# A change to a kernel

A Trainium2 kernel in raw Bass for eight cores. Each change is traced through the code before it is run; then its result is given, and at the end why.

## The inputs

From the reference program:

~~~python
D_MODEL = 1024
BATCH = 1
SEQ = 2048
DEPTH = 1
CHUNK = 64
N_MIXERS = 4
EXPAND = 2
D_INNER = EXPAND * D_MODEL
EPS = 1e-6
CONV_K = 31
FOX_HEAD_DIM = 128
FOX_HEADS = D_INNER // FOX_HEAD_DIM
QUERY_BLOCK = 128
GLA_HEADS = 4
GLA_KEY_DIM = D_INNER // 2
GLA_DK = GLA_KEY_DIM // GLA_HEADS
GLA_DV = D_INNER // GLA_HEADS
GLA_GATE_RANK = 16
GLA_GATE_NORM = 16.0
LRU_CONV_K = 4
LRU_BLOCKS = 16
LRU_BLOCK_W = D_INNER // LRU_BLOCKS
LRU_C = 8.0
kernel_name = "hybrid_interleaved_conv_fox_gla_rglru"
_drawn_inputs = setup_inputs
def setup_inputs(seed: int = 0) -> dict:
    key = jax.random.key(seed)
    ks = iter(jax.random.split(key, 40))
    f32 = jnp.float32
    def nrm(shape, scale):
        return jax.random.normal(next(ks), shape, f32) * scale
    def gain(shape):
        return 1.0 + nrm(shape, 0.01)
    n0, n1, n2, n3 = _count(0), _count(1), _count(2), _count(3)
    E, D = D_INNER, D_MODEL
    a0 = jax.random.uniform(next(ks), (n3, E), f32, 0.9, 0.999)
    s = a0 ** (1.0 / LRU_C)
    lam = jnp.log(s) - jnp.log1p(-s)
    return {
        "x": nrm((BATCH, SEQ, D), 1.0),
        "norm_g": gain((DEPTH, D)),
        "final_g": gain((D,)),
        "conv_w_in": nrm((n0, D, 3 * E), D ** -0.5),
        "conv_w_dw": nrm((n0, CONV_K, E), CONV_K ** -0.5),
        "conv_b_dw": nrm((n0, E), 0.02),
        "conv_ln_g": gain((n0, E)),
        "conv_ln_b": nrm((n0, E), 0.02),
        "conv_w_out": nrm((n0, E, D), E ** -0.5),
        "fox_w_in": nrm((n1, D, 4 * E + FOX_HEADS), D ** -0.5),
        "fox_b_f": 2.0 + nrm((n1, FOX_HEADS), 0.5),
        "fox_w_out": nrm((n1, E, D), E ** -0.5),
        "gla_w_in": nrm((n2, D, 2 * GLA_KEY_DIM + 2 * E), D ** -0.5),
        "gla_w_g1": nrm((n2, D, GLA_GATE_RANK), D ** -0.5),
        "gla_w_g2": nrm((n2, GLA_GATE_RANK, GLA_KEY_DIM), GLA_GATE_RANK ** -0.5),
        "gla_b_g": nrm((n2, GLA_KEY_DIM), 0.02),
        "gla_gn_g": gain((n2, GLA_DV)),
        "gla_w_out": nrm((n2, E, D), E ** -0.5),
        "lru_w_in": nrm((n3, D, 2 * E), D ** -0.5),
        "lru_w_conv": nrm((n3, LRU_CONV_K, E), LRU_CONV_K ** -0.5),
        "lru_b_conv": nrm((n3, E), 0.02),
        "lru_w_a": nrm((n3, LRU_BLOCKS, LRU_BLOCK_W, LRU_BLOCK_W), LRU_BLOCK_W ** -0.5),
        "lru_b_a": nrm((n3, E), 0.02),
        "lru_w_x": nrm((n3, LRU_BLOCKS, LRU_BLOCK_W, LRU_BLOCK_W), LRU_BLOCK_W ** -0.5),
        "lru_b_x": nrm((n3, E), 0.02),
        "lru_lam": lam,
        "lru_w_out": nrm((n3, E, D), E ** -0.5),
    }
def setup_inputs(seed=0):
    import zlib
    import numpy as np
    out = dict(_drawn_inputs(seed))
    spreads = {}
    factors = {'norm_g': 24.663,
     'final_g': 200.0,
     'conv_b_dw': 46.43,
     'conv_ln_g': 200.0,
     'conv_ln_b': 129.333}
    for name, (base, spread) in spreads.items():
        noise = np.random.default_rng([zlib.crc32(name.encode()), seed]).standard_normal(out[name].shape)
        drawn = base * np.exp(spread * noise) if base else spread * noise
        out[name] = __import__('jax').numpy.asarray(drawn.astype(out[name].dtype))
    for name, factor in factors.items():
        out[name] = (out[name] * factor).astype(out[name].dtype)
    return out
~~~

## The kernel

This version passes the check below.

~~~python
from contextlib import ExitStack
import concourse.bass as bass
from concourse import mybir
CORES = 8
P = 128
SEQ = 2048
D = 1024
E = 2048
TAPS = 31
EPS = 1e-6
BLOCKS = E // P
PAIRS = BLOCKS // 2
KD = D // P
TOK = SEQ // CORES
TILES = TOK // P
PAD = 32
T = PAD + TOK
FIRST = PAD - (TAPS - 1)
X_PIECES = 4
KX = KD // X_PIECES
XC = 96
X_COLS = T // XC
BANK = 512
PART_A, PART_B, PART_G = 0, 1, 2
GATES_AFTER_PAIR = (0, 1, 1, 1, 1, 1, 1, 1)
FULL_CHUNKS = (0,)
FULL_GATES = tuple(range(6, 16))
ACT_TAPS = 8
DVE_TAPS = TAPS - ACT_TAPS
ADDS = ACT_TAPS // 2
ACT_STEP, DVE_STEP = 3.9, 3.5
LOOK = 5
RAW, SPLIT, PROD, PACC, SQ, UBANKS = 6, 7, 4, 6, 4, 4
DVE_LO = tuple(range(5))
SHIFT_PAIRS = 2
CENTER_PAIRS = 3
MERGE_AT = 8
Y_GROUPS = [(0, 1), (1, 2)] + [(c, c + 2) for c in range(2, BLOCKS, 2)]
LAST_K = 4
def chunk_order():
    order, gates = [], iter(range(BLOCKS))
    for p in range(PAIRS):
        for blk in (2 * p, 2 * p + 1):
            order += [(PART_B, blk), (PART_A, blk)]
        order += [(PART_G, next(gates)) for _ in range(GATES_AFTER_PAIR[p])]
    return order + [(PART_G, blk) for blk in gates]
ORDER = chunk_order()
N_IN = len(ORDER)
N_ALL = N_IN + BLOCKS
AT = {chunk: i for i, chunk in enumerate(ORDER)}
FULL = [i < N_IN and (i in FULL_CHUNKS or ORDER[i][0] == PART_G and ORDER[i][1] in FULL_GATES) for i in range(N_ALL)]
RAW_GATES = sum(GATES_AFTER_PAIR[:PAIRS - 1])
def nth_split(i):
    return i - sum(FULL[:i])
SPLIT_CHUNKS = [i for i in range(N_ALL) if not FULL[i]]
EARLY = SPLIT_CHUNKS[nth_split(N_IN) + SPLIT - 1] + 1
def lo_on_dve(i):
    return i in DVE_LO
def nth_lo(i):
    return sum(lo_on_dve(j) == lo_on_dve(i) for j in SPLIT_CHUNKS if j < i)
def lo_slot_use(i):
    n = nth_split(i)
    return sum(not lo_on_dve(j) and (nth_split(j) - n) % SPLIT == 0 for j in SPLIT_CHUNKS if j < i) + 1
TAP, MERGE, CENTER = "tap", "merge", "center"
def conv_order():
    order = []
    for p in range(PAIRS):
        for n in range(2 * DVE_TAPS):
            order.append((TAP, p, n // 2, n % 2))
            if p and n == MERGE_AT:
                order += [(MERGE, p - 1, 0, side) for side in range(2)]
            if p == CENTER_PAIRS and n > MERGE_AT and (n - MERGE_AT) % 3 == 0 and (n - MERGE_AT) // 3 <= CENTER_PAIRS:
                order.append((CENTER, (n - MERGE_AT) // 3 - 1, 0, 0))
    return order + [(MERGE, PAIRS - 1, 0, side) for side in range(2)]
CONV = conv_order()
CONV_AT = {step: n for n, step in enumerate(CONV)}
def paced(count, budget, ready, fixed, cost):
    done, until, left = 0, [], 0.0
    for step in range(N_IN):
        left = min(left, 0.0) + budget - fixed(step)
        while done < count and left > 0 and ready(done) <= step:
            done, left = done + 1, left - cost
        until.append(done)
    return until
def split_next(step):
    return not FULL[step + LOOK] and lo_on_dve(step + LOOK)
ACT_UNTIL = paced(2 * ACT_TAPS * PAIRS, ACT_STEP, lambda n: AT[PART_A, 2 * (n // (2 * ACT_TAPS)) + 1] + 2,
                  lambda i: 1.90 * (not FULL[i + LOOK]) + 0.28 * (ORDER[i][0] != PART_A), 0.41)
def adds_ready(products):
    done = 0
    while done < 2 * ADDS * PAIRS:
        p, j, side = done // (2 * ADDS), done % (2 * ADDS) // 2 + 1, done % 2
        if 2 * ACT_TAPS * p + 4 * min(j, ADDS - 1) + 2 * side + 2 > products:
            break
        done += 1
    return done
def dve_ready(n):
    what, p, _, _ = CONV[n]
    if what == MERGE:
        return next((i + 2 for i in range(N_IN) if ACT_UNTIL[i] >= 2 * ACT_TAPS * (p + 1)), N_IN)
    return AT[PART_A, 2 * p + 1] + 1
DVE_UNTIL = paced(len(CONV), DVE_STEP, dve_ready,
                  lambda i: 1.14 * split_next(i) + 0.37 * (ORDER[i][0] == PART_A), 0.40)
def step_of(n):
    return next((i for i in range(N_IN) if DVE_UNTIL[i] > n), N_IN)
def centered_at(p):
    return CONV_AT[(CENTER, p, 0, 0) if p < CENTER_PAIRS else (MERGE, p, 0, 1)]
SHIFT_STEP = step_of(CONV_AT[MERGE, SHIFT_PAIRS - 1, 0, 1]) + 1
SQUARE_STEP = [max(step_of(centered_at(p)) + 1, step_of(centered_at(0)) + 1 + p) for p in range(PAIRS)]
SUM_STEP = [step + 1 for step in SQUARE_STEP]
assert SHIFT_STEP + 2 <= step_of(CONV_AT[TAP, CENTER_PAIRS, 0, 0]) < N_IN
def conv_block_kernel(nc, xT, x_rows, ident_in, vec_in, w_dw, final_g, w_in, w_out, out):
    f32, f32r = mybir.dt.float32, mybir.dt.float32r
    ALU, ACT = mybir.AluOpType, mybir.ActivationFunctionType
    ctx = ExitStack()
    with ctx:
        base = 16512
        used = [base]
        def place(name, cols, dtype, at=None):
            if at is None:
                at = used[0]
                used[0] = at + 4 * cols
            return nc.alloc_sbuf_tensor_at(name, [P, cols], dtype, offset=at)
        act_at = used[0]
        x_sb = place("x_sb", KD * T, f32)
        h = place("h", KD * T, f32)
        h_hi = place("h_hi", KD * T, f32r)
        h_lo = place("h_lo", KD * T, f32r)
        w_raw = place("w_raw", RAW * D, f32)
        w_hi = place("w_hi", SPLIT * D, f32r)
        w_lo = place("w_lo", SPLIT * D, f32r)
        v_at = used[0]
        v = place("v", BLOCKS * T, f32)
        sig = place("sig", 2 * T, f32)
        prod_at = used[0]
        prod = place("prod", PROD * 2 * TOK, f32)
        pacc = place("pacc", PACC * 2 * TOK, f32)
        c_at = used[0]
        conv = place("conv", BLOCKS * TOK, f32)
        gate = place("gate", BLOCKS * TOK, f32)
        ident = place("ident", P, f32)
        wdw = place("wdw", BLOCKS * TAPS, f32)
        vec = place("vec", 3 * BLOCKS + KD, f32)
        ones = place("ones", P, f32)
        ones_e = place("ones_e", P, f32)
        ones_s = place("ones_s", P, f32)
        shift = place("shift", TOK, f32)
        msq = place("msq", TOK, f32)
        diag = place("diag", X_COLS * XC, f32)
        stat = place("stat", 64, f32)
        assert used[0] <= 229344, used[0]
        x_sq = place("x_sq", KD * T, f32, c_at)
        x_sum = place("x_sum", T, f32, prod_at)
        y_hi = place("y_hi", BLOCKS * TOK, f32r, act_at)
        y_lo = place("y_lo", BLOCKS * TOK, f32r, act_at + 4 * BLOCKS * TOK)
        rows = place("rows", TILES * D, f32, v_at)
        fin_g = place("fin_g", D, f32, v_at + 4 * TILES * D)
        sq = place("sq", SQ * 2 * TOK, f32)
        var_bc = place("var_bc", TOK, f32)
        assert used[0] <= 229344, used[0]
        bdw, lng, lnb, nrm = vec[:, 0:16], vec[:, 16:32], vec[:, 32:48], vec[:, 48:56]
        half4, x_eps, x_r = stat[:, 0:4], stat[0:XC, 4:4 + X_COLS], stat[0:XC, 8:8 + X_COLS]
        v_var, v_eps, v_r = stat[:, 24:24 + TILES], stat[:, 12:12 + TILES], stat[:, 14:14 + TILES]
        row_ss, row_eps, row_r = stat[:, 16:20], stat[:, 20:22], stat[:, 22:24]
        u = [ctx.enter_context(nc.psum_tensor(f"u{n}", [P, BANK], f32)) for n in range(UBANKS)]
        acc = [ctx.enter_context(nc.psum_tensor(f"acc{n}", [P, BANK], f32)) for n in range(2)]
        bc_ps = ctx.enter_context(nc.psum_tensor("bc_ps", [P, BANK], f32))
        col_ps = ctx.enter_context(nc.psum_tensor("col_ps", [P, BANK], f32))
        def part(t, n, size):
            return t[:, n * size:(n + 1) * size]
        def hk(t, k, lo=FIRST):
            return t[:, k * T + lo:(k + 1) * T]
        def stationary(t, i, k):
            at = (nth_split(i) % SPLIT) * D + k * P
            return t[:, at:at + P]
        def tap(c, k):
            return v[:, c * T + FIRST + k:c * T + FIRST + k + TOK]
        def weight(c, k):
            return wdw[:, c * TAPS + k:c * TAPS + k + 1]
        def blocks_in(t, g):
            lo, hi = Y_GROUPS[g]
            return t[:, lo * TOK:hi * TOK]
        def blocks_of(t):
            return t.rearrange("p (c t) -> p c t", t=TOK)
        def over(ps, n):
            return ps.unsqueeze(1).broadcast_to([P, n, TOK])
        def sem(name):
            return ctx.enter_context(nc.semaphore(name))
        vec_in_sem, ident_loaded, wdw_in, fin_in = sem("vec_in"), sem("ident_in"), sem("wdw_in"), sem("fin_in")
        x_in = [sem(f"x_in{n}") for n in range(X_PIECES)]
        w_in_sem = [sem(f"w_in{n}") for n in range(RAW)]
        rows_in, rows_out = [sem(f"rows_in{n}") for n in range(TILES)], sem("rows_out")
        const_set, x_squared, x_added, x_col = sem("const_set"), sem("x_squared"), sem("x_added"), sem("x_col")
        x_eps_set, x_rstd, x_diag, x_bc = sem("x_eps_set"), sem("x_rstd"), sem("x_diag"), sem("x_bc")
        x_gained, h_set, h_hi_set, h_lo_set = sem("x_gained"), sem("h_set"), sem("h_hi_set"), sem("h_lo_set")
        hi_set, neg_set, lo_set, mm_done = sem("hi_set"), sem("neg_set"), sem("lo_set"), sem("mm_done")
        lo_added = [sem(f"lo_added{n}") for n in range(SPLIT)]
        sig_ready, v_ready, gate_ready, raw_silu = sem("sig_ready"), sem("v_ready"), sem("gate_ready"), sem("raw_silu")
        prod_ready, pool_added, tap_done = sem("prod_ready"), sem("pool_added"), sem("tap_done")
        conv_done, shift_bc, shift_set, centered = sem("conv_done"), sem("shift_bc"), sem("shift_set"), sem("centered")
        squared, square_used, mean_sq = sem("squared"), sem("square_used"), sem("mean_sq")
        var_set, var_col = sem("var_set"), sem("var_col")
        v_eps_set, v_rstd, v_diag, v_bc = sem("v_eps_set"), sem("v_rstd"), sem("v_diag"), sem("v_bc")
        mean_off, scaled, swished, gated = sem("mean_off"), sem("scaled"), sem("swished"), sem("gated")
        y_hi_set, y_lo_set, out_done = sem("y_hi_set"), sem("y_lo_set"), sem("out_done")
        fin_scaled, summed, row_sq = sem("fin_scaled"), sem("summed"), sem("row_sq")
        row_eps_set, row_rstd, row_done = sem("row_eps_set"), sem("row_rstd"), sem("row_done")
        def wait_loaded(eng, i):
            eng.wait_ge(w_in_sem[i % RAW], 16 * (i // RAW + 1))
        def wait_lo(eng, i):
            if lo_on_dve(i):
                eng.wait_ge(lo_set, nth_lo(i) + 1)
            else:
                eng.wait_ge(lo_added[nth_split(i) % SPLIT], 16 * lo_slot_use(i))
        def wait_used(eng, i):
            eng.wait_ge(mm_done, i + 1)
        def wait_drained(eng, i):
            kind, blk = ORDER[i]
            eng.wait_ge({PART_A: v_ready, PART_B: sig_ready, PART_G: gate_ready}[kind], blk + 1)
        def free_split_slot(eng, i):
            n = nth_split(i)
            if n >= SPLIT:
                wait_used(eng, SPLIT_CHUNKS[n - SPLIT])
        def adds_through(p, j, side):
            return 2 * ADDS * p + 2 * (j - 1) + side + 1
        def taps_through(p, j, side):
            return 2 * DVE_TAPS * p + 2 * j + side + 1
        def wait_centered(eng, p):
            if p < CENTER_PAIRS:
                eng.wait_ge(centered, p + 1)
            else:
                eng.wait_ge(conv_done, 2 * p + 2)
        def source(i):
            if i < N_IN:
                kind, blk = ORDER[i]
                return w_in[kind * BLOCKS + blk]
            return w_out[i - N_IN]
        def wait_raw_free(eng, i):
            if FULL[i]:
                wait_used(eng, i)
            elif lo_on_dve(i):
                eng.wait_ge(lo_set, nth_lo(i) + 1)
            else:
                eng.wait_ge(neg_set, nth_lo(i) + 1)
        block = ctx.enter_context(nc.Block())
        @block.sync
        def _(sp):
            def load_w(i):
                if i >= RAW:
                    wait_raw_free(sp, i - RAW)
                sp.dma_start(part(w_raw, i % RAW, D), source(i)).then_inc(w_in_sem[i % RAW], 16)
            sp.dma_start(vec[:, :], vec_in).then_inc(vec_in_sem, 16)
            for n in range(X_PIECES):
                sp.dma_start(part(x_sb, n, KX * T), xT[n]).then_inc(x_in[n], 16)
            load_w(0)
            sp.dma_start(ident[:, :], ident_in).then_inc(ident_loaded, 16)
            load_w(1)
            sp.dma_start(wdw[:, :], w_dw).then_inc(wdw_in, 16)
            for i in range(2, N_ALL - LAST_K):
                load_w(i)
            sp.wait_ge(conv_done, BLOCKS)
            sp.dma_start(fin_g[:, :], final_g.partition_broadcast(P)).then_inc(fin_in, 16)
            for t in range(TILES):
                sp.dma_start(part(rows, t, D), x_rows[t * P:(t + 1) * P, :]).then_inc(rows_in[t], 16)
            for i in range(N_ALL - LAST_K, N_ALL):
                load_w(i)
            for t in range(TILES):
                for b in range(2):
                    sp.wait_ge(row_done, 2 * t + b + 1)
                    sp.dma_start(out[t * P:(t + 1) * P, b * BANK:(b + 1) * BANK],
                                 part(rows, 2 * t + b, BANK)).then_inc(rows_out, 16)
            sp.wait_ge(rows_out, 2 * TILES * 16)
        @block.scalar
        def _(act):
            def make_hi(i):
                if FULL[i]:
                    return
                wait_loaded(act, i)
                free_split_slot(act, i)
                nc.scalar.activation(part(w_hi, nth_split(i) % SPLIT, D), part(w_raw, i % RAW, D), ACT.Copy)\
                  .then_inc(hi_set, 1)
                if not lo_on_dve(i):
                    nc.scalar.activation(part(w_lo, nth_split(i) % SPLIT, D), part(w_raw, i % RAW, D), ACT.Copy,
                                         scale=-1.0).then_inc(neg_set, 1)
            def drain(i):
                kind, blk = ORDER[i]
                if kind == PART_A:
                    return
                act.wait_ge(mm_done, i + 1)
                if kind == PART_B:
                    if blk >= 2:
                        act.wait_ge(v_ready, blk - 1)
                    nc.scalar.activation(part(sig, blk % 2, T)[:, FIRST:T], u[i % UBANKS][:, FIRST:T], ACT.Sigmoid)\
                      .then_inc(sig_ready, 1)
                else:
                    nc.scalar.activation(part(gate, blk, TOK), u[i % UBANKS][:, 0:TOK],
                                         ACT.Copy if blk < RAW_GATES else ACT.Silu).then_inc(gate_ready, 1)
            def products(lo, hi):
                for r in range(lo, hi):
                    p, n = r // (2 * ACT_TAPS), r % (2 * ACT_TAPS)
                    j, s, side = n // 4, n % 4 // 2, n % 2
                    c, k = 2 * p + s, 2 * j + side
                    if k == 0:
                        act.wait_ge(v_ready, c + 1)
                        if c >= PACC:
                            act.wait_ge(conv_done, c - PACC + 1)
                    if j == 0:
                        dst = part(pacc, c % PACC, 2 * TOK)
                    else:
                        fill = 2 * (ADDS - 1) * p + 2 * (j - 1) + s
                        if side == 0 and fill >= PROD:
                            p0, n0 = (fill - PROD) // (2 * (ADDS - 1)), (fill - PROD) % (2 * (ADDS - 1))
                            act.wait_ge(pool_added, adds_through(p0, n0 // 2 + 1, n0 % 2))
                        dst = part(prod, fill % PROD, 2 * TOK)
                    dst = dst[:, side * TOK:(side + 1) * TOK]
                    if k == 0:
                        nc.scalar.activation(dst, tap(c, k), ACT.Identity, scale=weight(c, k), bias=bdw[:, c:c + 1])\
                          .then_inc(prod_ready, 1)
                    else:
                        nc.scalar.activation(dst, tap(c, k), ACT.Copy, scale=weight(c, k)).then_inc(prod_ready, 1)
            def square(p):
                wait_centered(act, p)
                if p >= SQ:
                    act.wait_ge(square_used, p - SQ + 1)
                nc.scalar.activation(part(sq, p % SQ, 2 * TOK), part(conv, p, 2 * TOK), ACT.Square).then_inc(squared, 1)
            for n in range(X_PIECES):
                act.wait_ge(x_in[n], 16)
                nc.scalar.activation(part(x_sq, n, KX * T), part(x_sb, n, KX * T), ACT.Square).then_inc(x_squared, 1)
            for i in range(LOOK - 1):
                make_hi(i)
            for n in range(X_PIECES):
                act.wait_ge(h_set, n + 1)
                nc.scalar.activation(part(h_hi, n, KX * T), part(h, n, KX * T), ACT.Copy).then_inc(h_hi_set, 1)
            make_hi(LOOK - 1)
            act.wait_ge(wdw_in, 16)
            for i in range(N_IN):
                if i:
                    drain(i - 1)
                make_hi(i + LOOK)
                products(ACT_UNTIL[i - 1] if i else 0, ACT_UNTIL[i])
                if i == SHIFT_STEP + 1:
                    act.wait_ge(shift_bc, 1)
                    nc.scalar.activation(shift[:, :], bc_ps[:, 0:TOK], ACT.Copy).then_inc(shift_set, 1)
                for p in range(PAIRS):
                    if SQUARE_STEP[p] == i:
                        square(p)
            drain(N_IN - 1)
            products(ACT_UNTIL[N_IN - 1], 2 * ACT_TAPS * PAIRS)
            for p in range(PAIRS - 1):
                if SQUARE_STEP[p] >= N_IN:
                    square(p)
            for i in range(N_IN + LOOK, EARLY):
                make_hi(i)
            act.wait_ge(gate_ready, RAW_GATES)
            nc.scalar.activation(gate[:, 0:RAW_GATES * TOK], gate[:, 0:RAW_GATES * TOK], ACT.Silu).then_inc(raw_silu, 1)
            square(PAIRS - 1)
            act.wait_ge(square_used, PAIRS)
            nc.scalar.activation(msq[:, :], bc_ps[:, 0:TOK], ACT.Square).then_inc(mean_sq, 1)
            def swish(g):
                act.wait_ge(scaled, g + 1)
                for c in range(*Y_GROUPS[g]):
                    nc.scalar.activation(part(conv, c, TOK), part(conv, c, TOK), ACT.Silu,
                                         scale=lng[:, c:c + 1], bias=lnb[:, c:c + 1]).then_inc(swished, 1)
            def split_y(g):
                act.wait_ge(gated, g + 1)
                if g == 0:
                    wait_used(act, N_IN - 1)
                nc.scalar.activation(blocks_in(y_hi, g), blocks_in(conv, g), ACT.Copy).then_inc(y_hi_set, 1)
            swish(0)
            for g in range(len(Y_GROUPS)):
                if g + 1 < len(Y_GROUPS):
                    swish(g + 1)
                split_y(g)
                if g >= 2 and EARLY + g - 2 < N_ALL:
                    make_hi(EARLY + g - 2)
            for i in range(EARLY + len(Y_GROUPS) - 2, N_ALL):
                make_hi(i)
            for t in range(TILES):
                for b in range(2):
                    act.wait_ge(summed, 2 * t + b + 1)
                    nc.scalar.activation(u[2 * t + b][:, :], part(rows, 2 * t + b, BANK), ACT.Square,
                                         accum_out=row_ss[:, 2 * t + b:2 * t + b + 1]).then_inc(row_sq, 1)
        @block.vector
        def _(dve):
            def make_lo(i):
                if FULL[i] or not lo_on_dve(i):
                    return
                dve.wait_ge(hi_set, nth_split(i) + 1)
                slot = nth_split(i) % SPLIT
                nc.vector.tensor_tensor(part(w_lo, slot, D), part(w_raw, i % RAW, D),
                                        part(w_hi, slot, D).bitcast(f32), ALU.subtract).then_inc(lo_set, 1)
            def glu(i):
                kind, blk = ORDER[i]
                if kind != PART_A:
                    return
                dve.wait_ge(mm_done, i + 1)
                dve.wait_ge(sig_ready, blk + 1)
                nc.vector.tensor_tensor(part(v, blk, T)[:, FIRST:T], u[i % UBANKS][:, FIRST:T],
                                        part(sig, blk % 2, T)[:, FIRST:T], ALU.mult).then_inc(v_ready, 1)
            def conv_steps(lo, hi):
                for what, p, j, side in CONV[lo:hi]:
                    c = 2 * p + side
                    if what == TAP:
                        conv_tap(p, j, side, c)
                    elif what == MERGE:
                        dve.wait_ge(pool_added, adds_through(p, ADDS, side))
                        dve.wait_ge(tap_done, taps_through(p, DVE_TAPS - 1, side))
                        nc.vector.tensor_tensor(part(conv, c, TOK), part(conv, c, TOK),
                                                part(pacc, c % PACC, 2 * TOK)[:, 0:TOK], ALU.add).then_inc(conv_done, 1)
                    else:
                        dve.wait_ge(shift_set, 1)
                        dve.wait_ge(conv_done, 2 * p + 2)
                        piece = blocks_of(part(conv, p, 2 * TOK))
                        nc.vector.tensor_tensor(piece, piece, over(shift[:, :], 2), ALU.subtract).then_inc(centered, 1)
            def conv_tap(p, j, side, c):
                a, k = acc[side][:, 0:TOK], ACT_TAPS + j
                if j:
                    dve.wait_ge(tap_done, taps_through(p, j - 1, side))
                else:
                    dve.wait_ge(v_ready, c + 1)
                    if p:
                        dve.wait_ge(tap_done, taps_through(p - 1, DVE_TAPS - 1, side))
                if j == 0 and p < CENTER_PAIRS:
                    nc.vector.tensor_scalar(a, tap(c, k), weight(c, k), None, op0=ALU.mult).then_inc(tap_done, 1)
                elif j == 0:
                    dve.wait_ge(shift_set, 1)
                    nc.vector.scalar_tensor_tensor(out=a, in0=tap(c, k), scalar=weight(c, k), in1=shift[:, :],
                                                   op0=ALU.mult, op1=ALU.subtract).then_inc(tap_done, 1)
                else:
                    nc.vector.scalar_tensor_tensor(out=a if j < DVE_TAPS - 1 else part(conv, c, TOK), in0=tap(c, k),
                                                   scalar=weight(c, k), in1=a, op0=ALU.mult, op1=ALU.add)\
                      .then_inc(tap_done, 1)
            nc.vector.memset(half4, -0.5).then_inc(const_set, 1)
            nc.vector.memset(ones[:, :], 1.0).then_inc(const_set, 1)
            nc.vector.memset(ones_e[:, :], 1.0 / E).then_inc(const_set, 1)
            nc.vector.memset(ones_s[:, :], 1.0 / (2 * P * SHIFT_PAIRS)).then_inc(const_set, 1)
            for n in range(1, X_PIECES):
                dve.wait_ge(x_squared, n + 1)
                if n > 1:
                    dve.wait_ge(x_added, n - 1)
                nc.vector.tensor_tensor(part(x_sq, 0, KX * T), part(x_sq, 0, KX * T), part(x_sq, n, KX * T), ALU.add)\
                  .then_inc(x_added, 1)
            dve.wait_ge(x_added, X_PIECES - 1)
            nc.vector.tensor_tensor(x_sum[:, :], x_sq[:, 0:T], x_sq[:, T:2 * T], ALU.add).then_inc(x_added, 1)
            dve.wait_ge(x_col, 1)
            nc.vector.tensor_scalar(x_eps, col_ps[0:XC, 0:X_COLS], 1.0 / D, EPS, op0=ALU.mult, op1=ALU.add)\
              .then_inc(x_eps_set, 1)
            dve.wait_ge(ident_loaded, 16)
            dve.wait_ge(x_rstd, 1)
            for n in range(X_COLS):
                nc.vector.tensor_scalar(diag[0:XC, n * XC:(n + 1) * XC], ident[0:XC, 0:XC], x_r[:, n:n + 1], None,
                                        op0=ALU.mult).then_inc(x_diag, 1)
            make_lo(0)
            make_lo(1)
            dve.wait_ge(x_bc, 1)
            for n in range(X_PIECES + 1):
                if n < X_PIECES:
                    dve.wait_ge(x_gained, KX * (n + 1))
                    piece = part(h, n, KX * T).rearrange("p (k t) -> p k t", t=T)
                    nc.vector.tensor_tensor(piece, piece, bc_ps[:, 0:T].unsqueeze(1).broadcast_to([P, KX, T]), ALU.mult)\
                      .then_inc(h_set, 1)
                if n:
                    dve.wait_ge(h_hi_set, n)
                    nc.vector.tensor_tensor(part(h_lo, n - 1, KX * T), part(h, n - 1, KX * T),
                                            part(h_hi, n - 1, KX * T).bitcast(f32), ALU.subtract).then_inc(h_lo_set, 1)
            for i in range(2, LOOK):
                make_lo(i)
            dve.wait_ge(wdw_in, 16)
            for i in range(N_IN):
                if i:
                    glu(i - 1)
                make_lo(i + LOOK)
                conv_steps(DVE_UNTIL[i - 1] if i else 0, DVE_UNTIL[i])
            conv_steps(DVE_UNTIL[N_IN - 1], len(CONV))
            dve.wait_ge(mean_sq, 1)
            nc.vector.tensor_tensor(var_bc[:, :], col_ps[:, 0:TOK], msq[:, :], ALU.subtract).then_inc(var_set, 1)
            dve.wait_ge(var_set, 1)
            for t in range(TILES):
                nc.vector.scalar_tensor_tensor(out=diag[:, t * P:(t + 1) * P], in0=var_bc[:, t * P:(t + 1) * P], scalar=1.0,
                                               in1=ident[:, :], op0=ALU.mult, op1=ALU.mult,
                                               accum_out=v_var[:, t:t + 1]).then_inc(var_col, 1)
            dve.wait_ge(var_col, TILES)
            nc.vector.tensor_scalar(v_eps, v_var, EPS, None, op0=ALU.add).then_inc(v_eps_set, 1)
            dve.wait_ge(v_rstd, 1)
            for t in range(TILES):
                nc.vector.tensor_scalar(diag[:, t * P:(t + 1) * P], ident[:, :], v_r[:, t:t + 1], None, op0=ALU.mult)\
                  .then_inc(v_diag, 1)
            def take_mean_off(g):
                piece, n = blocks_of(blocks_in(conv, g)), Y_GROUPS[g][1] - Y_GROUPS[g][0]
                nc.vector.tensor_tensor(piece, piece, over(bc_ps[:, 0:TOK], n), ALU.subtract).then_inc(mean_off, 1)
            def scale(g):
                piece, n = blocks_of(blocks_in(conv, g)), Y_GROUPS[g][1] - Y_GROUPS[g][0]
                dve.wait_ge(mean_off, g + 1)
                nc.vector.tensor_tensor(piece, piece, over(col_ps[:, 0:TOK], n), ALU.mult).then_inc(scaled, 1)
            def apply_gate(g):
                hi = Y_GROUPS[g][1]
                dve.wait_ge(swished, hi)
                dve.wait_ge(raw_silu, 1)
                dve.wait_ge(gate_ready, max(hi, RAW_GATES))
                nc.vector.tensor_tensor(blocks_in(conv, g), blocks_in(conv, g), blocks_in(gate, g), ALU.mult)\
                  .then_inc(gated, 1)
            def split_y(g):
                dve.wait_ge(y_hi_set, g + 1)
                nc.vector.tensor_tensor(blocks_in(y_lo, g), blocks_in(conv, g), blocks_in(y_hi, g).bitcast(f32),
                                        ALU.subtract).then_inc(y_lo_set, 1)
            for g in range(4):
                take_mean_off(g)
            dve.wait_ge(v_bc, 1)
            scale(0)
            scale(1)
            for g in range(len(Y_GROUPS)):
                apply_gate(g)
                if g + 2 < len(Y_GROUPS):
                    if g + 4 < len(Y_GROUPS):
                        take_mean_off(g + 4)
                    scale(g + 2)
                split_y(g)
            dve.wait_ge(fin_in, 16)
            nc.vector.tensor_scalar(fin_g[:, :], fin_g[:, :], float(D) ** 0.5, None, op0=ALU.mult).then_inc(fin_scaled, 1)
            for t in range(TILES):
                dve.wait_ge(rows_in[t], 16)
                for b in range(2):
                    dve.wait_ge(out_done, 2 * t + b + 1)
                    nc.vector.tensor_tensor(part(rows, 2 * t + b, BANK), u[2 * t + b][:, :], part(rows, 2 * t + b, BANK),
                                            ALU.add).then_inc(summed, 1)
                dve.wait_ge(row_sq, 2 * t + 2)
                nc.vector.tensor_scalar(row_eps[:, t:t + 1], row_ss[:, 2 * t:2 * t + 1], row_ss[:, 2 * t + 1:2 * t + 2],
                                        float(D) * EPS, op0=ALU.add, op1=ALU.add).then_inc(row_eps_set, 1)
                dve.wait_ge(row_rstd, t + 1)
                dve.wait_ge(fin_scaled, 1)
                for b in range(2):
                    half = part(rows, 2 * t + b, BANK)
                    nc.vector.scalar_tensor_tensor(out=half, in0=half, scalar=row_r[:, t:t + 1],
                                                   in1=part(fin_g, b, BANK), op0=ALU.mult, op1=ALU.mult)\
                      .then_inc(row_done, 1)
        @block.gpsimd
        def _(pool):
            pool.wait_ge(vec_in_sem, 16)
            for k in range(KD):
                if k % KX == 0:
                    pool.wait_ge(x_in[k // KX], 16)
                nc.gpsimd.tensor_scalar(part(h, k, T), part(x_sb, k, T), nrm[:, k:k + 1], 1.0,
                                        op0=ALU.mult, op1=ALU.mult).then_inc(x_gained, 1)
            pool.wait_ge(const_set, 1)
            pool.wait_ge(x_eps_set, 1)
            nc.gpsimd.tensor_tensor(x_r, x_eps, half4[0:XC, 0:X_COLS], ALU.pow).then_inc(x_rstd, 1)
            def add_lo(i):
                if FULL[i] or lo_on_dve(i):
                    return
                pool.wait_ge(neg_set, nth_lo(i) + 1)
                slot = nth_split(i) % SPLIT
                pool.dma_start(part(w_lo, slot, D), source(i), accum_op=ALU.add).then_inc(lo_added[slot], 16)
            def add_products(lo, hi):
                for n in range(lo, hi):
                    p, j, side = n // (2 * ADDS), n % (2 * ADDS) // 2 + 1, n % 2
                    total = part(pacc, (2 * p + side) % PACC, 2 * TOK)
                    if j < ADDS:
                        pool.wait_ge(prod_ready, 2 * ACT_TAPS * p + 4 * j + 2 * side + 2)
                        if j > 1:
                            pool.wait_ge(pool_added, adds_through(p, j - 1, side))
                        fill = 2 * (ADDS - 1) * p + 2 * (j - 1) + side
                        nc.gpsimd.tensor_tensor(total, total, part(prod, fill % PROD, 2 * TOK), ALU.add)\
                          .then_inc(pool_added, 1)
                    else:
                        pool.wait_ge(pool_added, adds_through(p, ADDS - 1, side))
                        nc.gpsimd.tensor_tensor(total[:, 0:TOK], total[:, 0:TOK], total[:, TOK:2 * TOK], ALU.add)\
                          .then_inc(pool_added, 1)
            for i in range(DVE_LO[-1] + 1, LOOK):
                add_lo(i)
            for i in range(N_IN):
                add_lo(i + LOOK)
                add_products(adds_ready(ACT_UNTIL[i - 1]) if i else 0, adds_ready(ACT_UNTIL[i]))
            add_products(adds_ready(ACT_UNTIL[N_IN - 1]), 2 * ADDS * PAIRS)
            for i in range(N_IN + LOOK, EARLY):
                add_lo(i)
            pool.wait_ge(v_eps_set, 1)
            nc.gpsimd.tensor_tensor(v_r, v_eps, half4[:, 0:TILES], ALU.pow).then_inc(v_rstd, 1)
            for i in range(EARLY, N_ALL):
                add_lo(i)
            for t in range(TILES):
                pool.wait_ge(row_eps_set, t + 1)
                nc.gpsimd.tensor_tensor(row_r[:, t:t + 1], row_eps[:, t:t + 1], half4[:, 0:1], ALU.pow).then_inc(row_rstd, 1)
        @block.tensor
        def _(pe):
            pe.wait_ge(const_set, 4)
            pe.wait_ge(x_added, X_PIECES)
            for n in range(X_COLS):
                last = nc.tensor.matmul(col_ps[0:XC, n:n + 1], x_sum[:, n * XC:(n + 1) * XC], ones[:, 0:1],
                                        start=True, stop=True)
            last.then_inc(x_col, 1)
            pe.wait_ge(x_diag, X_COLS)
            for n in range(X_COLS):
                last = nc.tensor.matmul(bc_ps[:, n * XC:(n + 1) * XC], ones[0:XC, :], diag[0:XC, n * XC:(n + 1) * XC],
                                        start=True, stop=True)
            last.then_inc(x_bc, 1)
            def project(i):
                lo = PAD if ORDER[i][0] == PART_G else FIRST
                to = u[i % UBANKS][:, 0:TOK] if lo == PAD else u[i % UBANKS][:, FIRST:T]
                if i >= UBANKS:
                    wait_drained(pe, i - UBANKS)
                if FULL[i]:
                    wait_loaded(pe, i)
                    for k in range(KD):
                        if i == 0 and k % KX == 0:
                            pe.wait_ge(h_set, k // KX + 1)
                        at = (i % RAW) * D + k * P
                        last = nc.tensor.matmul(to, w_raw[:, at:at + P], hk(h, k, lo), start=k == 0, stop=k == KD - 1)
                else:
                    wait_lo(pe, i)
                    for k in range(KD):
                        if i == SPLIT_CHUNKS[0] and k % KX == 0:
                            pe.wait_ge(h_lo_set, k // KX + 1)
                        for n, (w, hp) in enumerate(((w_hi, h_hi), (w_hi, h_lo), (w_lo, h_hi))):
                            last = nc.tensor.matmul(to, stationary(w, i, k), hk(hp, k, lo),
                                                    start=k == 0 and n == 0, stop=k == KD - 1 and n == 2)
                last.then_inc(mm_done, 1)
            def sum_for_shift():
                for c in range(2 * SHIFT_PAIRS):
                    pe.wait_ge(conv_done, c + 1)
                    last = nc.tensor.matmul(bc_ps[:, 0:TOK], ones_s[:, :], part(conv, c, TOK),
                                            start=c == 0, stop=c == 2 * SHIFT_PAIRS - 1)
                last.then_inc(shift_bc, 1)
            def add_sums(p):
                wait_centered(pe, p)
                if p == 0:
                    pe.wait_ge(shift_set, 1)
                for side in range(2):
                    nc.tensor.matmul(bc_ps[:, 0:TOK], ones_e[:, :], part(conv, 2 * p + side, TOK),
                                     start=p == 0 and side == 0, stop=p == PAIRS - 1 and side == 1)
                pe.wait_ge(squared, p + 1)
                for side in range(2):
                    last = nc.tensor.matmul(col_ps[:, 0:TOK], ones_e[:, :], part(sq, 2 * (p % SQ) + side, TOK),
                                            start=p == 0 and side == 0, stop=p == PAIRS - 1 and side == 1)
                last.then_inc(square_used, 1)
            for i in range(N_IN):
                project(i)
                if i == SHIFT_STEP:
                    sum_for_shift()
                for p in range(PAIRS):
                    if SUM_STEP[p] == i:
                        add_sums(p)
            for p in range(PAIRS):
                if SUM_STEP[p] >= N_IN:
                    add_sums(p)
            pe.wait_ge(v_diag, TILES)
            for t in range(TILES):
                last = nc.tensor.matmul(col_ps[:, t * P:(t + 1) * P], ones[:, :], diag[:, t * P:(t + 1) * P],
                                        start=True, stop=True)
            last.then_inc(v_bc, 1)
            def wait_y(k):
                pe.wait_ge(y_lo_set, next(g for g, (lo, hi) in enumerate(Y_GROUPS) if k < hi) + 1)
            def out_step(k, t, b, last_k):
                i = N_IN + k
                for n, (yp, w) in enumerate(((y_hi, w_hi), (y_lo, w_hi), (y_hi, w_lo))):
                    at = (nth_split(i) % SPLIT) * D + b * BANK
                    last = nc.tensor.matmul(u[2 * t + b][:, :], yp[:, k * TOK + t * P:k * TOK + (t + 1) * P],
                                            w[:, at:at + BANK], start=k == 0 and n == 0, stop=last_k and n == 2)
                return last
            for i in range(N_IN - UBANKS, N_IN):
                wait_drained(pe, i)
            for k in range(BLOCKS - LAST_K):
                wait_lo(pe, N_IN + k)
                wait_y(k)
                for t in range(TILES):
                    for b in range(2):
                        last = out_step(k, t, b, False)
                last.then_inc(mm_done, 1)
            for t in range(TILES):
                for b in range(2):
                    for k in range(BLOCKS - LAST_K, BLOCKS):
                        if t == 0 and b == 0:
                            wait_lo(pe, N_IN + k)
                            wait_y(k)
                        last = out_step(k, t, b, k == BLOCKS - 1)
                    last.then_inc(out_done, 1)
def kernel(**inputs):
    import numpy as np
    import concourse.bacc as bacc
    from concourse import mybir as mb
    from concourse.bass_utils import run_bass_kernel_spmd
    def arr(name):
        return np.asarray(inputs[name])
    def by_partition(a):
        return np.ascontiguousarray(a.reshape(-1, P).T)
    x = arr("x")
    tokens = x.reshape(SEQ, D)
    padded = np.concatenate([np.zeros((PAD, D), tokens.dtype), tokens])
    shared = {
        "ident": np.eye(P, dtype=np.float32),
        "vec": np.ascontiguousarray(np.concatenate(
            [by_partition(arr("conv_b_dw")[0]), by_partition(arr("conv_ln_g")[0]),
             by_partition(arr("conv_ln_b")[0]), by_partition(arr("norm_g")[0])], axis=1)),
        "w_dw": np.ascontiguousarray(
            arr("conv_w_dw")[0].reshape(TAPS, BLOCKS, P).transpose(2, 1, 0).reshape(P, BLOCKS * TAPS)),
        "final_g": np.ascontiguousarray(arr("final_g")),
        "w_in": np.ascontiguousarray(
            arr("conv_w_in")[0].reshape(KD, P, 3 * BLOCKS, P).transpose(2, 1, 0, 3).reshape(3 * BLOCKS, P, KD * P)),
        "w_out": np.ascontiguousarray(arr("conv_w_out")[0].reshape(BLOCKS, P, D)),
    }
    in_maps = []
    for core in range(CORES):
        mine = padded[core * TOK:core * TOK + T]
        in_maps.append({
            "xT": np.ascontiguousarray(
                mine.reshape(T, X_PIECES, KX, P).transpose(1, 3, 2, 0).reshape(X_PIECES, P, KX * T)),
            "x_rows": np.ascontiguousarray(tokens[core * TOK:(core + 1) * TOK]), **shared})
    nc = bacc.Bacc("TRN2", target_bir_lowering=False, num_devices=1)
    names = ("xT", "x_rows", "ident", "vec", "w_dw", "final_g", "w_in", "w_out")
    args = [nc.dram_tensor(f"{n}_dram", in_maps[0][n].shape, mb.dt.from_np(in_maps[0][n].dtype),
                           kind="ExternalInput").ap() for n in names]
    out = nc.dram_tensor("out_dram", (TOK, D), mb.dt.float32, kind="ExternalOutput").ap()
    conv_block_kernel(nc, *args, out)
    r = run_bass_kernel_spmd(nc, [{f"{n}_dram": m[n] for n in names} for m in in_maps], core_ids=list(range(CORES)))
    return np.concatenate([r.results[core]["out_dram"] for core in range(CORES)]).reshape(x.shape)
~~~

## The check

Each version is built for the chip and then run in the instruction-level simulator with its race detector on. The run must end, and the outputs must be finite and agree with the reference within bounds. A version can fail by a data race, a semaphore race, a deadlock, NaN or inf, wrong values, a read of memory that it has not written, or a refusal by the build. The simulator fills memory that was never written with NaN and refuses most reads of bytes that still belong to an earlier tile.

## Change 1, to the kernel above

~~~diff
--- before.py
+++ after.py
@@ -25,13 +25,13 @@
 GATES_AFTER_PAIR = (0, 1, 1, 1, 1, 1, 1, 1)
 FULL_CHUNKS = (0,)
 FULL_GATES = tuple(range(6, 16))
-ACT_TAPS = 8
+ACT_TAPS = 12
 DVE_TAPS = TAPS - ACT_TAPS
 ADDS = ACT_TAPS // 2
-ACT_STEP, DVE_STEP = 3.9, 3.5
-LOOK = 5
+ACT_STEP, DVE_STEP = 3.4, 3.4
+LOOK = 4
 RAW, SPLIT, PROD, PACC, SQ, UBANKS = 6, 7, 4, 6, 4, 4
-DVE_LO = tuple(range(5))
+DVE_LO = tuple(i for i in range(4 * BLOCKS) if i < 5 or i % 2 == 0)
 SHIFT_PAIRS = 2
 CENTER_PAIRS = 3
 MERGE_AT = 8
@@ -85,7 +85,7 @@
 def split_next(step):
     return not FULL[step + LOOK] and lo_on_dve(step + LOOK)
 ACT_UNTIL = paced(2 * ACT_TAPS * PAIRS, ACT_STEP, lambda n: AT[PART_A, 2 * (n // (2 * ACT_TAPS)) + 1] + 2,
-                  lambda i: 1.90 * (not FULL[i + LOOK]) + 0.28 * (ORDER[i][0] != PART_A), 0.41)
+                  lambda i: 0.95 * (not FULL[i + LOOK]) * (1 if lo_on_dve(i + LOOK) else 2) + 0.28 * (ORDER[i][0] != PART_A), 0.41)
 def adds_ready(products):
     done = 0
     while done < 2 * ADDS * PAIRS:
@@ -515,6 +515,10 @@
                         take_mean_off(g + 4)
                     scale(g + 2)
                 split_y(g)
+                if g >= 2 and EARLY + g - 2 < N_ALL:
+                    make_lo(EARLY + g - 2)
+            for i in range(EARLY + len(Y_GROUPS) - 2, N_ALL):
+                make_lo(i)
             dve.wait_ge(fin_in, 16)
             nc.vector.tensor_scalar(fin_g[:, :], fin_g[:, :], float(D) ** 0.5, None, op0=ALU.mult).then_inc(fin_scaled, 1)
             for t in range(TILES):
@@ -565,8 +569,6 @@
                         pool.wait_ge(pool_added, adds_through(p, ADDS - 1, side))
                         nc.gpsimd.tensor_tensor(total[:, 0:TOK], total[:, 0:TOK], total[:, TOK:2 * TOK], ALU.add)\
                           .then_inc(pool_added, 1)
-            for i in range(DVE_LO[-1] + 1, LOOK):
-                add_lo(i)
             for i in range(N_IN):
                 add_lo(i + LOOK)
                 add_products(adds_ready(ACT_UNTIL[i - 1]) if i else 0, adds_ready(ACT_UNTIL[i]))
~~~

### Trace

1. Hunks in order.
   - Constants: `ACT_TAPS` 8 to 12 (so `DVE_TAPS` 19, `ADDS` 6), both step budgets 3.4, `LOOK` 4. `DVE_LO` becomes 0 to 4 plus every even index to 62. This touches `lo_set`, `neg_set`, `lo_added`, `w_lo` and `w_raw` frees.
   - `ACT_UNTIL`: the fixed cost of a split is 0.95 or 1.90.
   - Vector queue: `make_lo` in the output phase, from `EARLY` on.
   - Pool queue: the prologue loop `range(DVE_LO[-1] + 1, LOOK)` is removed.

2. Chunk numbering. Pair 0 occupies indices 0 to 3, pair 1 occupies 4 to 7, gate 0 is at 8, and so on. Pair 7 is at 34 to 37, gate 6 at 38, and gates 7 to 15 at 39 to 47. `N_IN` = 48 and `N_ALL` = 64. Full chunks are 0 and 38 to 47, eleven in all, so `nth_split(48)` = 37. Every output chunk is split, so `EARLY` = `SPLIT_CHUNKS[43] + 1` = 55.

3. Tap counts. Products per pair are 24, with j from 0 to 5. Fills per pair are `2 * (ADDS - 1)` = 10, and the slot release uses the same division by 10 as the fill. Adds per pair are 12, the last at j = 6 folding the halves. The Vector taps take k = 12 to 30, and 12 + 19 = 31 covers the kernel once. The counts agree on all three queues.

4. Does the build assertion on `SHIFT_STEP` still hold? Pair 1's merge sits after tap 8 of pair 2, leaving 29 taps before pair 3's first. A step places at most about nine taps at 3.4 / 0.40, and an even step in this stretch loses 1.14 of its budget to `make_lo`. Pair 3's first tap must not be placed in the merge's step or the next two. Those hold at most about 8 + 6 + 8 taps, fewer than 29, so the lower bound holds. Pair 3's start falls in the twenties even with a delay for the merge, well below 48. For the last pair, Vector cost is 323 × 0.40 = 129.2 against roughly 125 of budget from step 4, so `SQUARE_STEP[7]` stays at or above 48 and `square(7)` is issued once.

5. The removed Pool loop. With the old constants it was `range(5, 5)`; with the new ones it would be `range(63, 4)`. Both are empty. Prologue chunks 1, 2 and 3 are all in `DVE_LO`, made by `make_lo(1)` and `range(2, LOOK)`. Nothing goes missing.

6. Main loop, lo halves. At i = 0 `make_lo(4)` runs. At i = 1, chunk 5 goes to Pool: the scalar queue writes the negated copy, then `add_lo` waits on `neg_set`. A middle trip i = 20 makes chunk 24 on Vector. `make_lo` writes its `w_lo` slot only after `hi_set`, and the matching `make_hi` passed `free_split_slot`, so an earlier user of the slot is finished. Mixed slots are counted by `lo_slot_use`, which skips Vector chunks. The last trip i = 47 handles chunk 51. Vector has then made 48 and 50, Pool 49 and 51.

7. Who makes chunks 52, 53 and 54? The scalar queue has `for i in range(N_IN + LOOK, EARLY): make_hi(i)`, which is 52, 53, 54. Pool has the same range with `add_lo(i)`, but `if FULL[i] or lo_on_dve(i): return` drops 52 and 54. On Vector, after `conv_steps(DVE_UNTIL[N_IN - 1], len(CONV))` the next line is `dve.wait_ge(mean_sq, 1)`. The new calls begin at `EARLY + g - 2` with g = 2, which is 55, and the tail loop starts at 55 + 9 - 2 = 62. No queue calls `make_lo(52)` or `make_lo(54)`.

8. Counting `lo_set`. Let B be its value after chunk 50, so `nth_lo(52)` = B. Waits ask: 52 for B+1, 54 for B+2, 56 for B+3, 58 for B+4, 60 for B+5, 62 for B+6. Remaining increments come from 56, 58, 60 and 62, ending at B+4.

9. Does something stop before those run out?
   - `make_lo(56)` at g = 3 needs `hi_set` through 56. Load 56 waits for chunk 50's lo (done), and the slot waits for chunk 49's matmuls, k = 1, which are available. It sets B+1.
   - Load 58 waits on `lo_set` for 52, B+1, now met. PE's k = 4 also passes.
   - `make_lo(58)` at g = 5 needs `hi` 58 and chunk 51 used; it sets B+2. Load 60 and PE's k = 6 pass.
   - `make_lo(60)` at g = 7 needs load 60 and chunk 53 used; it sets B+3. Load 62 and k = 8 pass.
   - `make_lo(62)` in the tail needs chunk 55 used, k = 7; it sets B+4. k = 10 passes.
   
   PE then reaches the last block and `wait_lo(pe, N_IN + k)` for k = 12, chunk 60, asks B+5. Nothing is left to provide it.

10. Are there races on the way? PE's read for chunk 52 is of slot 41 mod 7 = 6, last written for chunk 35 by Pool's DMA, which PE waited for earlier. The bytes are stale weights but written and ordered. Chunk 54 reads slot 1, left by chunk 37, likewise. The raw slots: load 58 overwrites the slot of 52, whose reader `make_hi(52)` precedes `make_hi(56)` on the scalar queue, and `make_lo(56)` waited for the latter's `hi_set`. That is ordered. The shifted `lo_set` waits pass later than their own chunk would need, so each read still follows its writer where one exists. All `lo_set` increments come from the Vector queue in order, so no alternative set of increments can meet a wait.

11. Correction to one possible reading: the stale slots would give wrong sums in `u`, but the stores need `row_done`, which needs `summed`, which needs `out_done`. PE increments `out_done` only after its wait on chunk 60. No such sum reaches the output.

12. Other waiters at the stop: Vector stands at `dve.wait_ge(out_done, 1)`, scalar at `summed`, Pool at `row_eps_set`, sync at `row_done`. All depend on PE, and PE on an increment that is not in the program.

13. Weighing. Missing `make_lo` for 52 and 54 is certain on every schedule, and leaves `lo_set` two short. Wrong partial sums exist but are not compared, since the run cannot end. The forecast is a deadlock in the output projection at chunk 60, with no ordering fault found before it.

Verdict before the run: it deadlocks (chance of passing: 3 in 100).

### Result

The version deadlocked.

~~~text
DeadlockException: Deadlock detected!
simulate(): machine quiescent with 18 timeline(s) still parked — deadlock:
  Core 0: PE is stuck at I-3467 (EventSemaphore, just before kernel.py:658): lo_set (Sem131) is 26 and must be >= 27. Everything found on this core that adds to it has run; DVE I-1792 (TensorTensor, kernel.py:390) is the last in program order.
  Core 0: PL is stuck at I-2144 (TensorT
~~~

## Trying a fix

Steps 7 to 9 found this fault. `B` is 22, so the message's `lo_set` of 26 is B+4, and the required 27 is B+5, chunk 60's count on PE. The second `PL` line is cut. Vector must make chunks 52 and 54 before `mean_sq`, beside the scalar loop.

~~~diff
--- before.py
+++ after.py
@@ -473,4 +473,6 @@
                 conv_steps(DVE_UNTIL[i - 1] if i else 0, DVE_UNTIL[i])
             conv_steps(DVE_UNTIL[N_IN - 1], len(CONV))
+            for i in range(N_IN + LOOK, EARLY):
+                make_lo(i)
             dve.wait_ge(mean_sq, 1)
             nc.vector.tensor_tensor(var_bc[:, :], col_ps[:, 0:TOK], msq[:, :], ALU.subtract).then_inc(var_set, 1)
~~~

The new loop adds chunks 52 and 54, so `lo_set` ends at 28 and every wait matches its own chunk. The scalar queue makes those high halves before `square(PAIRS - 1)`, needing only finished projections and loads that precede `conv_done`, so no cycle with `mean_sq` arises. Their slots were last used by chunks 35 and 37. No memory is added. The remaining risk is an output-phase ordering or value fault that the deadlock hid; none appears in the counts. Chance of passing: 91 in 100.

The patched version passed the check.

The run confirms that the added Vector loop ends the deadlock and that the outputs agree within bounds; the patched version was not run on a chip. The patch cures the fault, since `make_lo(52)` and `make_lo(54)` now write low halves that no queue wrote. The place before the wait on `mean_sq` is a choice and not a need, since `mean_sq` depends on neither low half. The patch gives up no part of the change. The removed Pool loop is empty either way, and no other place needs mending.

## Why change 1 failed

The deciding rule comes from the code: each split chunk in `DVE_LO` must get one `make_lo`, which both writes its low half and adds one to `lo_set`, on every stretch of chunks that the scalar queue's `make_hi` walks.

Before the change, `DVE_LO = tuple(range(5))` put every output chunk on Pool, whose own loop over `range(N_IN + LOOK, EARLY)` covers this stretch.

A chip would hang too (not run): the Trainium skill's page on debugging hangs lists unsatisfiable semaphore waits as a cause.

The trace in hindsight. Step 7 decided it, and steps 8 and 9 placed the stop; all three hold against the message.

The result settles where PE halts and how far `lo_set` gets. The positions of the other engines in step 12 agree with the code, but the message is cut off within Pool's line.

The stale `w_lo` slots of step 10 come from the same two missing calls, and the patched version writes both. Step 4 used approximate pacing, and the passing run bears out its conclusions.

To carry over. When work on a range of chunks moves to another engine, list every loop that walked that range on the old engine (prologue, main, gap, tail) and check that the new engine does the work once for every chunk that moved, whichever of its loops does it. Then compare total increments with the highest wait.
